# A change to a kernel

A Trainium2 kernel in Tile. Each change is traced through the code before it is run; then its result is given, and at the end why.

## The inputs

From the reference program:

~~~python
D_MODEL = 1024
BATCH = 1
SEQ = 256
DEPTH = 2
N_EVEN = (DEPTH + 1) // 2
N_ODD = DEPTH // 2
A_WIDTH = D_MODEL // 2
A_HEADS = 4
A_HEAD_DIM = A_WIDTH // A_HEADS
MLSTM_CHUNK = 128
CONV_WIDTH = 5
B_WIDTH = D_MODEL - A_WIDTH
B_GROUPS = 4
B_GROUP_DIM = B_WIDTH // B_GROUPS
SGU_CHUNK = 128
AB_IN = 4 * A_WIDTH + 4 * A_HEADS + 2 * B_WIDTH
C_HEADS = 16
C_NOPE = 64
C_ROPE = 32
C_V = 64
Q_LORA = 384
KV_LORA = 256
C_IN = Q_LORA + KV_LORA + C_ROPE
ROPE_BASE = 10000.0
Q_BLOCK = 128
D_FF = 4 * D_MODEL
EPS = 1e-6
DEPTH_2 = 1
N_HEADS = 16
HEAD_DIM = D_MODEL // N_HEADS
N_MIXERS = 2
CHUNK = 64
LEFT_CHUNKS = 8
BAND = (LEFT_CHUNKS + 1) * CHUNK
REL_CLIP = 128
N_REL = (CHUNK - 1) + REL_CLIP + 1
D_FF_2 = int(math.ceil(D_MODEL * 8 / 3 / 256) * 256)
N_A_LAYERS = (DEPTH_2 + N_MIXERS - 1) // N_MIXERS
RMS_EPS = 1e-6
_drawn_inputs = setup_inputs
def setup_inputs(seed=0):
    out = dict(first_inputs(seed))
    for name, value in second_inputs(seed + 1).items():
        if name != "x":
            out[name + "_2"] = value
    return out
def setup_inputs(seed=0):
    import zlib
    import numpy as np
    out = dict(_drawn_inputs(seed))
    spreads = {}
    factors = {'ab_norm': 2.903,
     'ab_head_g': 7.141,
     'ab_v_g': 7.022,
     'ab_bs': 7.614,
     'c_norm': 8.0,
     'c_q_g': 8.0,
     'c_kv_g': 8.0,
     'g_pre_mix_2': 3.263,
     'g_post_mix_2': 3.514,
     'g_pre_ffn_2': 3.67,
     'g_post_ffn_2': 4.847}
    for name, (base, spread) in spreads.items():
        noise = np.random.default_rng([zlib.crc32(name.encode()), seed]).standard_normal(out[name].shape)
        drawn = base * np.exp(spread * noise) if base else spread * noise
        out[name] = __import__('jax').numpy.asarray(drawn.astype(out[name].dtype))
    for name, factor in factors.items():
        out[name] = (out[name] * factor).astype(out[name].dtype)
    return out
~~~

## The kernel

This version passes the check below. Parts that the changes do not touch are left out, as marked.

~~~python
import math
from contextlib import ExitStack, nullcontext
import numpy as np
import concourse.bass as bass
import concourse.tile as tile
from concourse import mybir
from concourse._compat import with_exitstack
F32 = mybir.dt.float32
F32R = mybir.dt.float32r
BF16 = mybir.dt.bfloat16
I32 = mybir.dt.int32
AF = mybir.ActivationFunctionType
ALU = mybir.AluOpType
AX = mybir.AxisListType.X
P = 128
T = 256
D = 1024
KB = D // P
NH = 16
BLK = 16
DFF = 4096
DFF2 = 2816
EPS = 1e-6
# ... lines 24 to 30 stand in the diff
for _name, _w in (
    ("ab_norm", 8), ("c_norm", 8), ("ffn_norm0", 8), ("ffn_norm1", 8), ("final_norm", 8),
    ("g_pre_mix", 8), ("g_pre_ffn", 8),
    ("q_g", 3), ("kv_g", 2), ("conv", 40), ("head_g", 4), ("v_g", 4),
    ("freq", 1), ("sign", 1),
):
    _COLS[_name] = (_n, _w)
    _n += _w
NCOLS = _n
_TWO_PI = 2.0 * math.pi
def spread(ap, axis, n):
    shape = list(ap.shape)
    shape[axis] = n
    return ap.broadcast_to(shape)
def _parts(v, bits, n):
    out = []
    for _ in range(n):
# ... lines 48 to 50 left out
        out.append(p)
# ... lines 52 to 54 left out
PI_SAFE = float(np.nextafter(np.float32(math.pi), np.float32(0)))
ON_POOL = {"w_qk01": (1,), "w_qk23": (1,), "w_vb": (1,), "w_u": (1,), "w_oa": (1,), "w_ab_out": (1,),
           "w_cin": (2,), "w_uq": (1,), "w_uv": (0,), "w_c_out": (2, 3),
           "w1_1": (0, 1), "w_o2": (1, 2, 3)}
class Later:
    def __init__(self):
        self.now, self.q, self.n = 0.0, [], 0
    def __call__(self, dt, fn):
        self.n += 1
        self.q.append((self.now + dt, self.n, fn))
        self.q.sort(key=lambda e: e[:2])
    def tick(self, dt):
        self.now += dt
        while self.q and self.q[0][0] <= self.now:
            self.q.pop(0)[2]()
    def flush(self):
        while self.q:
            self.q.pop(0)[2]()
class Stream:
    RAW = 3
    BUFS = 4
    def __init__(self, tc, later, raw_pool, hl_pool, items, on_pool=()):
        nc = tc.nc
        self.tc, self.behind = tc, None
        self.on_pool = set(on_pool)
        self.nc, self.later, self.raw_pool, self.hl_pool, self.items = nc, later, raw_pool, hl_pool, items
        self.raw, self.hl, self.todo = {}, {}, {}
        self.n_dma = self.n_split = self.n_use = self.n_plan = 0
    def dma(self, parts=1, between=None):
# ... lines 84 to 89 left out
        for j in range(parts):
            s = slice(j * w // parts, (j + 1) * w // parts)
# ... lines 92 to 97 left out
    def split(self):
# ... lines 99 to 118 left out
        for n, s in enumerate(parts):
            steps.append(lambda s=s: h(s))
            steps.append(lambda s=s, last=n == len(parts) - 1: l(s, last))
        self.todo[i] = steps
    def step(self, i):
# ... lines 124 to 127 left out
        if self.todo[i]:
            self.todo[i].pop(0)()
# ... lines 130 to 133 left out
    def get(self):
        i = self.n_use
        self.n_plan = max(self.n_plan, i + 1)
        self.force(i)
        self.n_use += 1
        return self.hl.pop(i)
    def done(self, held=1, t=0.3):
        while self.n_plan < min(self.n_use + self.BUFS - held, len(self.items)):
            i = self.n_plan
            self.n_plan += 1
            for _ in range(2 * self.parts(i)):
                self.later(t, lambda i=i: self.step(i))
                t += 2.5 / self.parts(i)
@with_exitstack
def block_kernel(ctx, tc, a, out):
# ... lines 149 to 151 left out
    keep = ctx.enter_context(tc.tile_pool(name="keep", bufs=1))
    rawp = ctx.enter_context(tc.tile_pool(name="rawp", bufs=Stream.RAW))
    gap = ctx.enter_context(tc.tile_pool(name="gap", bufs=1))
    hlp = ctx.enter_context(tc.tile_pool(name="hlp", bufs=Stream.BUFS))
# ... lines 156 to 162 left out
    def mmt():
        return mm.tile([P, 512], F32, tag="mm", name="mm")
    def auxt():
        return aux.tile([P, 512], F32, tag="aux", name="aux")
    head = keep.tile([P, NCOLS + KB * T], F32, name="head")
    cols = head[:, 0:NCOLS]
    x = head[:, NCOLS:].rearrange("p (k t) -> p k t", k=KB)
    ident = keep.tile([P, P], F32, name="ident")
    ones = keep.tile([P, P], F32, name="ones")
    ones_r = keep.tile([P, P], F32R, name="ones_r")
    nhalf = keep.tile([P, 8], F32, name="nhalf")
    warm = keep.tile([P, 1], F32, name="warm")
    r_col = [keep.tile([P, 2], F32, name=f"r_col{i}") for i in range(2)]
    rbc = [keep.tile([P, T], F32, name=f"rbc{i}") for i in range(2)]
    s_acc = [keep.tile([P, T], F32, name=f"s_acc{i}") for i in range(2)]
    gfp = keep.tile([P, KB], F32, name="gfp")
    keep.tile([P, PAD_X], F32, name="pad_x")
# ... lines 180 to 192 stand in the diff
        if n == "w_cin":
            items[-1] = items[-1][:, 0:KB * P]
        on_pool += [first + i for i in ON_POOL.get(n, ())]
    later = Later()
    S = Stream(tc, later, rawp, hlp, items, on_pool)
    def load_x(k0, k1):
        c = slice(NCOLS + k0 * T if k0 else 0, NCOLS + k1 * T)
        nc.sync.dma_start(head[:, c], a["head"][:, c])
    parts = {0: (0, 1), 1: (1, 2), 2: (2, 4), 4: (4, 6), 6: (6, 8)}
    for i in range(2):
        S.dma(parts=4, between=lambda j, i=i: load_x(*parts[4 * i + j]) if 4 * i + j in parts else None)
    S.dma()
    dve.memset(ones, 1.0)
    pool.memset(nhalf, -0.5)
    pool.tensor_copy(ones_r, ones)
    ps = auxt()
    for _ in range(WARM_UP):
        pe.matmul(ps[:, 0:P], ones, ones, start=True, stop=True)
    act.activation(warm, ones[:, 0:1], AF.Exp)
    def sel(t, src, fill, base, cm, step, cmp):
        pool.affine_select(t, src, pattern=[[step, t.shape[-1]]], compare_op=cmp, fill=fill,
                           base=base, channel_multiplier=cm)
    sel(ident, ones, 0.0, 0, 1, -1, ALU.is_equal)
# ... lines 216 to 221 stand in the diff
    def per_k(t, n=KB):
        return [t[:, k] for k in range(n)]
    XH, XL = per_k(xh), per_k(xl)
    state = {}
    def split_x(k, src, scale):
        act.activation(xh[:, k], src, AF.Copy, scale=scale)
        dve.scalar_tensor_tensor(xl[:, k], src, scale, xh[:, k].bitcast(F32), op0=ALU.mult,
                                 op1=ALU.subtract)
    def split_lo(k, g):
        dve.scalar_tensor_tensor(xl[:, k], x[:, k], col(g, k), xh[:, k].bitcast(F32), op0=ALU.mult,
                                 op1=ALU.subtract)
    def stat(k, src, acc, last=KB - 1, scale=1.0):
        if k == 0:
            act.activation(acc, src, AF.Square, scale=scale)
        else:
            sq = tmp.tile([P, T], F32, tag="sq", name="sq", bufs=3)
            act.activation(sq, src, AF.Square, scale=scale)
            state["sum"] = (dve if k == last else pool).tensor_tensor(acc, acc, sq, op=ALU.add)
    def colsum(acc):
        ps = auxt()
        for tt in range(2):
            pe.matmul(ps[:, tt:tt + 1], acc[:, tt * P:(tt + 1) * P], ones[:, 0:1], start=True, stop=True)
        return ps[:, 0:2]
    def rsq(dst, ps, inv_n, eps=EPS):
        v = tmp.tile([P, 2], F32, tag="v2", name="v2")
        dve.tensor_scalar(v, ps, inv_n, eps, op0=ALU.mult, op1=ALU.add)
        pool.tensor_tensor(dst, v, nhalf[:, 0:2], op=ALU.pow)
    def diag(c2, scale=None):
        dg = tmp.tile([P, 2, 2, P], F32R, tag="dg", name="dg", bufs=2)
        for tt in range(2):
            c, h = c2[:, tt:tt + 1], dg[:, 0, tt]
            if scale is not None:
                cs = tmp.tile([P, 1], F32, tag="cs", name="cs")
                dve.tensor_scalar(cs, c, scale, None, op0=ALU.mult)
                c = cs
            dve.tensor_scalar(h, ident, c, None, op0=ALU.mult)
            dve.scalar_tensor_tensor(dg[:, 1, tt], ident, c, h.bitcast(F32), op0=ALU.mult, op1=ALU.subtract)
        return dg
    def spread_rows(dst, dg):
        ps = auxt()
        for i in range(2):
            pe.matmul(ps[:, 0:T], ones_r, dg[:, i].rearrange("p a b -> p (a b)"), start=i == 0, stop=i == 1)
        S.behind = act.activation(dst, ps[:, 0:T], AF.Copy)
    def bcast(dst, c2, scale=None, dt=0.0):
        dg = diag(c2, scale)
        if dt:
            later(dt, lambda: spread_rows(dst, dg))
        else:
            spread_rows(dst, dg)
    def thin(w, g):
        o = _COLS[g][0]
        ws = tmp.tile([P, T], F32, tag="rs", name="ws").rearrange("p (k c) -> p k c", k=KB)
        dve.tensor_tensor(ws, w, spread(cols[:, o:o + KB].unsqueeze(2), 2, 32), op=ALU.mult)
        ps = auxt()
# ... lines 276 to 279 left out
        later.tick(1.0)
        return ps[:, 0:T]
    def three(ps, wh, wl, h, l, start, stop):
        pe.matmul(ps, wh, h, start=start, stop=False)
        pe.matmul(ps, wh, l, start=False, stop=False)
        pe.matmul(ps, wl, h, start=False, stop=stop)
        later.tick(0.33)
    def tgemm(h, l, nk, nm, evac, group=2, bpc=BLK, lead=0, ks=None, pre=None, psums={}):
        m = 0
        if lead:
            nch = lead * nk // BLK
            chs = [S.get() for _ in range(nch)]
            pss = [None] * lead
            ks = ks or list(range(nk))
            for j, k in enumerate(ks):
                if pre and j in pre:
                    pre[j]()
                for i in range(lead):
                    if j == 0:
                        pss[i] = mmt()
                    c, b = divmod(i * nk + k, BLK)
                    wh, wl = chs[c]
                    s = slice(b * P, (b + 1) * P)
                    three(pss[i][:, 0:T], wh[:, s], wl[:, s], h[k], l[k], j == 0, j == nk - 1)
            for i in range(lead):
                evac(i, pss[i][:, 0:T].rearrange("p (a b) -> p a b", a=1))
            S.done()
            m = lead
        b = 0
        wh = wl = None
        while m < nm:
            g = min(group, nm - m)
            ps = psums.get(m, mmt)().rearrange("p (a b) -> p a b", a=2)
            for i in range(g):
                for k in range(nk):
                    if b == bpc:
                        S.done()
                        b = 0
                    if b == 0:
                        wh, wl = S.get()
                    s = slice(b * P, (b + 1) * P)
                    three(ps[:, i], wh[:, s], wl[:, s], h[k], l[k], k == 0, k == nk - 1)
                    b += 1
            evac(m, ps[:, 0:g])
            if b == bpc:
                S.done()
                b = 0
            m += g
        if b:
            S.done()
    def mgemm(h, l, nk, evac, per=4, apart=False, hook=None):
        pss = [mmt() for _ in range(2)]
        n = nk // per
        def part(tt, k, w):
            wh, wl = w
            s = slice(k % per * 512, (k % per + 1) * 512)
            ts = slice(tt * P, (tt + 1) * P)
# ... lines 337 to 360 left out
    def tgemm_tok(h, l, nk, evac, psum, hook=None):
        pss = [[psum() for _ in range(2)] for _ in range(2)]
        def part(tt, n, k, w):
            wh, wl = w
            ts, ns = slice(tt * P, (tt + 1) * P), slice((k % 2 * 2 + n) * 512, (k % 2 * 2 + n + 1) * 512)
# ... lines 366 to 383 left out
        S.done(held=2)
        for tt in range(2):
# ... lines 386 to 389 left out
    def residual(m, ps, acc, g):
        for i in range(ps.shape[1]):
            k = m + i
            dve.tensor_tensor(x[:, k], ps[:, i], x[:, k], op=ALU.add)
            stat(k, x[:, k], acc)
            split_x(k, x[:, k], col(g, k))
# ... lines 396 to 403 left out
    def ffn(acc_in, acc_out, g_next, extra=None, side=None):
        with tc.tile_pool(name="ffn", bufs=1) as fp:
# ... lines 406 to 426 left out
    with tc.tile_pool(name="ab", bufs=1) as ap:
# ... lines 428 to 504 left out
        def gates_scan():
# ... lines 506 to 508 left out
            for tt in range(2):
                ts = slice(tt * P, (tt + 1) * P)
# ... lines 511 to 516 left out
        def gates_tok():
            pm = auxt()
            for tt in range(2):
                ts = slice(tt * P, (tt + 1) * P)
# ... lines 521 to 539 left out
        def gates_E(hd):
# ... lines 541 to 545 left out
            for i in range(2):
                j = hd + i
                a0, a1 = a_t[:, 0, j:j + 1], a_t[:, 1, j:j + 1]
                if j < 4:
                    act.activation(E[:, j, 0:2], pm[:, i].rearrange("p (a b) -> p a b", a=2), AF.Exp, scale=-1.0,
                                   bias=a0)
                    act.activation(E[:, j, 2], pm[:, i, P:T], AF.Exp, scale=-1.0, bias=a1)
                else:
                    act.activation(E[:, j, 0], pm[:, i, 0:P], AF.Exp, scale=-1.0, bias=a0)
                    act.activation(E[:, j, 1:3], pm[:, i].rearrange("p (a b) -> p a b", a=2), AF.Exp, scale=-1.0,
                                   bias=a1)
# ... lines 557 to 584 left out
        with tc.tile_pool(name="mix", bufs=2) as mp:
# ... lines 586 to 596 left out
            def ml_scores(h):
# ... lines 598 to 601 left out
                sc = P ** -0.5
# ... lines 603 to 686 left out
            mctx = tc.manual_schedule(engines={mybir.EngineType.PE})
            mctx.__enter__()
            tgemm(XH, XL, KB, 4, qk_evac)
            tgemm(XH, XL, KB, 4, lambda m, ps: qk_evac(4 + m, ps))
# ... lines 691 to 696 left out
            mgemm(XH, XL, KB, vb_evac)
            mctx.__exit__(None, None, None)
# ... lines 699 to 701 left out
            tgemm(XH, XL, KB, 4, u_evac)
            yah = ap.tile([P, 2, 4, T], F32R, tag="E", name="yah")
            YH = per_k(yah[:, 0], 4) + per_k(ybh, 4)
            YL = per_k(yah[:, 1], 4) + per_k(ybl, 4)
# ... lines 706 to 710 left out
            tgemm(XH, XL, KB, 4, oa_evac)
            for h in range(2, 4):
                later((2.0, 2.7)[h - 2], lambda h=h: ha(h))
            tgemm(YH, YL, KB, 8, lambda m, ps: residual(m, ps, s_acc[1], "ffn_norm0"), lead=4,
                  ks=[4, 5, 6, 7, 0, 1, 2, 3])
        cpool.__exit__(None, None, None)
    def rope_tables(fp):
# ... lines 718 to 725 left out
        dve.tensor_scalar(nf, ang, 1.0 / _TWO_PI, MAGIC, op0=ALU.mult, op1=ALU.add)
        dve.tensor_scalar(nf, nf, MAGIC, None, op0=ALU.subtract)
        dve.tensor_scalar(nh, nf, 1.0 / 2048, MAGIC, op0=ALU.mult, op1=ALU.add)
        dve.tensor_scalar(nh, nh, MAGIC, 2048.0, op0=ALU.subtract, op1=ALU.mult)
        dve.tensor_tensor(nf, nf, nh, op=ALU.subtract)
        for c in PI_PARTS:
            for n_ in (nh, nf):
                dve.scalar_tensor_tensor(ang, n_, -c, ang, op0=ALU.mult, op1=ALU.add)
        dve.tensor_scalar(ang, ang, PI_SAFE, -PI_SAFE, op0=ALU.min, op1=ALU.max)
        act.activation(nf, ang, AF.Abs)
        dve.tensor_scalar(nf, nf, -1.0, math.pi / 2, op0=ALU.mult, op1=ALU.add)
        act.activation(sinT, ang, AF.Sin)
        act.activation(cosT, nf, AF.Sin)
        dve.tensor_scalar(sinT, sinT, col("sign", 0), None, op0=ALU.mult)
        act.activation(warm, cosT[:, 0:1], AF.Exp)
# ... lines 741 to 755 stand in the diff
        srq = ap.tile([P, 2], F32, name="srq")
        nsrq = ap.tile([P, 2], F32, name="nsrq")
        pst = {"kv": auxt(), "q": auxt()}
        wkr = mp.tile([P, KB, 32], F32, tag="wkr", name="wkr", bufs=1)
        act.dma_start(wkr, a["w_ckr"])
        def c_stat(key):
            for tt in range(2):
                pe.matmul(pst[key][:, tt:tt + 1], state[key][:, tt * P:(tt + 1) * P], ones[:, 0:1],
                          start=True, stop=True)
        def lat_rms(dst, key, n):
            c_stat(key)
            t = mp.tile([P, 2], F32, tag="lr", name="lr")
            dve.tensor_tensor(t, pst[key][:, 0:2], r2, op=ALU.mult)
            dve.tensor_scalar(t, t, 1.0 / n, EPS, op0=ALU.mult, op1=ALU.add)
            pool.tensor_tensor(t, t, nhalf[:, 0:2], op=ALU.pow)
            dve.tensor_tensor(dst, t, r_col[0], op=ALU.mult)
        def rq_chain():
            lat_rms(rq, "q", 384)
            pool.tensor_scalar(srq, rq, 96.0 ** -0.5, None, op0=ALU.mult)
# ... lines 775 to 799 stand in the diff
                    state[key] = sq
                else:
                    n = mp.tile([P, T], F32, tag="sqa", name="sqa", bufs=2)
# ... lines 803 to 925 stand in the diff
    def final_evac(m, ps, rb):
        for i in range(ps.shape[1]):
            k = m + i
            t = tmp.tile([P, T], F32, tag="rs", name="rs")
            dve.tensor_tensor(t, ps[:, i], rb, op=ALU.mult)
            dve.tensor_tensor(x[:, k], t, x[:, k], op=ALU.add)
            split_x(k, x[:, k], gfp[:, k:k + 1])
            stat(k, x[:, k], s_acc[0])
            stat(k, x[:, k], s_acc[1], scale=col("final_norm", k))
    ffn(s_acc[1], None, None, extra=final_evac)
    def post_norm(tt):
        v = tmp.tile([P, 1], F32, tag="v1", name="v1")
        dve.tensor_scalar(v, ss[:, tt, 0:1], ss[:, tt, 1:2], EPS, op0=ALU.add, op1=ALU.add)
        pool.tensor_tensor(r1[:, tt:tt + 1], v, nhalf[:, 0:1], op=ALU.pow)
    b2 = ctx.enter_context(tc.tile_pool(name="b2", bufs=1))
    xt = b2.tile([P, 2, D], F32, name="xt")
# ... lines 942 to 946 left out
    def row(i):
        t = b2.tile([P, D], F32, tag="row", name="row")
        act.dma_start(t, a["rows"][:, i].broadcast_to([P, D]))
        return t
    fin_row = row(0)
    def square(src, acc, scale):
        sq = tmp.tile([P, 512], BF16, tag="sq", name="junk", bufs=3)
        act.activation(sq, src, AF.Square, scale=scale, accum_out=acc)
    RD = D ** -0.5
    with tc.tile_pool(name="cra", bufs=1) as ap, tc.tile_pool(name="crt", bufs=2) as mp:
        LX = 383
        er = ap.tile([NH, LX + 192], F32, tag="v", name="er")
        ext, rel = er[:, 0:LX], er[:, LX:]
        B = ap.tile([P, NH, T], F32, name="B")
        act.dma_start(rel, a["rel_rev"])
        pool.tensor_copy(ext[:, 0:127], spread(rel[:, 0:1], 1, 127))
        pool.tensor_copy(ext[:, 127:319], rel)
        pool.tensor_copy(ext[:, 319:383], spread(rel[:, 191:192], 1, 64))
        dext = dram.tile([NH, LX], F32, name="dext")
        act.dma_start(dext, ext)
        for q in range(4):
            src = dext[:, 0:T]
            act.dma_start(B[32 * q:32 * q + 32], bass.AP(
                tensor=src.tensor, offset=src.offset + 127 - 32 * q - 31, ap=[[1, 32], [LX, NH], [1, T]]))
        qT = [ap.tile([P, T], F32, tag="q", name="qT", bufs=8) for _ in range(8)]
        kT = [ap.tile([P, T], F32, tag="k", name="kT", bufs=8) for _ in range(8)]
        v = ap.tile([P, 2, D], F32, tag="v", name="v")
        yh, yl = [None] * KB, [None] * KB
        R = ap.tile([P, 2], F32, name="R")
        def qk_chain():
            rf = r_col[0]
            c0, c1 = colsum(s_acc[0]), colsum(s_acc[1])
            rsq(rf, c0, 1.0 / D)
            t = mp.tile([P, 2], F32, tag="lr", name="lr")
            dve.tensor_tensor(t, rf, rf, op=ALU.mult)
            dve.tensor_tensor(t, t, c1, op=ALU.mult)
            rsq(R, t, 1.0 / D)
            dve.tensor_tensor(R, R, rf, op=ALU.mult)
            bcast(rbc[1], R, scale=0.125, dt=3.3)
            bcast(rbc[0], R, dt=4.3)
        def x_tok(tt, b):
            ps = auxt()
# ... lines 989 to 1009 left out
        tgemm(XH, XL, KB, 16, qk_out, lead=4, psums={4: auxt})
        st_p, st_t = {}, {}
        QS = (slice(0, P), slice(P, 3 * P))
        KS = (slice(0, P), slice(0, T))
        HALF = (slice(0, 64), slice(64, P))
        def sc(j):
            pss = [auxt(), auxt()]
            for qt in range(2):
                for i, rr in enumerate(HALF):
                    pe.matmul(pss[i][:, QS[qt]], qT[j][rr, qt * P:(qt + 1) * P], kT[j][rr, KS[qt]],
                              start=True, stop=True)
            later.tick(0.65)
            mx = mp.tile([P, 4], F32, tag="mx", name="mx", bufs=3)
            nm = mp.tile([P, 4], F32, tag="nm", name="nm", bufs=3)
            sm = mp.tile([P, 4], F32, tag="sm", name="sm", bufs=5)
            prs = []
            for i in range(2):
                pr = mp.tile([P, 3 * P], F32, tag="pr", name="pr", bufs=10)
                prs.append(pr)
                for qt in range(2):
                    c = 2 * i + qt
                    dve.tensor_tensor_reduce(pr[:, QS[qt]], pss[i][:, QS[qt]], B[:, 2 * j + i, P * (1 - qt):T],
                                             op0=ALU.add, op1=ALU.max, scale=1.0, scalar=-3.0e38,
                                             accum_out=mx[:, c:c + 1])
            dve.tensor_scalar(nm, mx, -1.0, None, op0=ALU.mult)
            for i in range(2):
                for qt in range(2):
                    c = 2 * i + qt
                    S.behind = act.activation(prs[i][:, QS[qt]], prs[i][:, QS[qt]], AF.Exp, bias=nm[:, c:c + 1],
                                              accum_out=sm[:, c:c + 1])
            st_p[j] = (prs, sm)
        def nrm(j):
            prs, sm = st_p[j]
            dve.reciprocal(sm, sm)
            for i in range(2):
                for qt in range(2):
                    c = 2 * i + qt
                    (pool if i else dve).tensor_scalar(prs[i][:, QS[qt]], prs[i][:, QS[qt]], sm[:, c:c + 1], None,
                                                       op0=ALU.mult)
        def tr(j):
            prs, sm = st_p.pop(j)
            st_t[j] = []
            for i in range(2):
                ps = auxt()
                for n in range(3):
                    pe.transpose(ps[:, n * P:(n + 1) * P], prs[i][:, n * P:(n + 1) * P], ident)
                pT = mp.tile([P, 3 * P], F32, tag="pT", name="pT", bufs=4)
                (act.activation(pT, ps[:, 0:3 * P], AF.Copy) if i else dve.tensor_copy(pT, ps[:, 0:3 * P]))
                st_t[j].append(pT)
            later.tick(0.65)
        def pv(j):
            pTs = st_t.pop(j)
            o = auxt()
            for kt in range(2):
                for i, rr in enumerate(HALF):
                    pe.matmul(o[rr, kt * P:T], v[:, kt, (2 * j + i) * 64:(2 * j + i + 1) * 64],
                              pTs[i][:, T * kt:T + P * kt], start=kt == 0, stop=kt == 1)
            later.tick(0.65)
            yh[j] = ap.tile([P, T], F32R, tag="q", name="yh", bufs=8)
            yl[j] = ap.tile([P, T], F32R, tag="k", name="yl", bufs=8)
            S.behind = act.activation(yh[j], o[:, 0:T], AF.Copy)
            dve.tensor_tensor(yl[j], o[:, 0:T], yh[j].bitcast(F32), op=ALU.subtract)
        def attend(s):
            for j in range(NH // 2):
                if s == 2 * j + 9:
                    pv(j)
            for j in range(NH // 2):
                if s == 2 * j + 7:
                    tr(j)
            for j in range(NH // 2):
                if s == 2 * j + 2:
                    nrm(j)
                if s == 2 * j:
                    sc(j)
        def v_evac(n):
            return lambda tt, ps: act.activation(v[:, tt, n * 512:(n + 1) * 512], ps, AF.Copy, scale=R[:, tt:tt + 1])
        mctx = tc.manual_schedule(engines={mybir.EngineType.PE})
        mctx.__enter__()
        mgemm(XH, XL, KB, v_evac(0), hook=attend)
        mgemm(XH, XL, KB, v_evac(1), hook=lambda k: attend(8 + k))
# ... lines 1090 to 1105 left out
        def x_feat(tt, b):
            ps = auxt()
            ts = slice(tt * P, (tt + 1) * P)
# ... lines 1109 to 1120 left out
        tgemm_tok(yh, yl, KB, wo_evac, mmt, hook=lambda s: attend(16 + s))
    with tc.tile_pool(name="swi", bufs=1) as ap, tc.tile_pool(name="swt", bufs=2) as mp:
# ... lines 1123 to 1140 left out
        def gu_feat(tt):
            ps = auxt()
            ts = slice(tt * P, (tt + 1) * P)
# ... lines 1144 to 1155 left out
        mgemm(XH, XL, KB, gate_tok, apart=True)
        mctx.__exit__(None, None, None)
        mgemm(XH, XL, KB, up_tok, apart=True)
        tgemm(XH, XL, KB, 2 * NF - 8, lambda m, ps: gu_out(4 + m // 2, ps[:, 0], ps[:, 1]))
        ffn_row = row(2)
        def down_evac(tt, n, ps):
            ns = slice(n * 512, (n + 1) * 512)
# ... lines 1163 to 1167 left out
            if n:
                for b in range(2):
                    bs = slice(b * 512, (b + 1) * 512)
                    y = ap.tile([P, 512], F32, tag="y", name="y", bufs=4)
                    dve.scalar_tensor_tensor(y, mg[:, tt, bs], r1[:, tt:tt + 1], xt[:, tt, bs],
                                             op0=ALU.mult, op1=ALU.add)
                    (nc.sync if b else act).dma_start(out[:, tt, bs], y)
        tgemm_tok(per_k(hh, NF), per_k(hl, NF), NF, down_evac, auxt)
def _blocks(w, bpc=BLK):
    k, m = w.shape
    b = w.reshape(k // P, P, m // P, P).transpose(2, 0, 1, 3).reshape(-1, P, P)
    n = b.shape[0] // bpc
    return np.ascontiguousarray(b.reshape(n, bpc, P, P).transpose(0, 2, 1, 3).reshape(n, P, bpc * P))
def _rows(w, per=4):
    k, m = w.shape
    b = w.reshape(k // P // per, per, P, m // 512, 512).transpose(3, 0, 2, 1, 4)
    return np.ascontiguousarray(b.reshape(-1, P, per * 512))
def _full(w):
    k, m = w.shape
    return np.ascontiguousarray(w.reshape(k // P // 2, 2, P, m).transpose(0, 2, 1, 3).reshape(-1, P, 2 * m))
def _flat(w):
    k, m = w.shape
    return np.ascontiguousarray(w.reshape(k // P, P, m).transpose(1, 0, 2).reshape(P, -1))
def _thin(w):
    o = np.zeros((P, KB, 32), w.dtype)
    o[:, :, :w.shape[1]] = w.reshape(KB, P, -1).transpose(1, 0, 2)
    return o
def _col(v):
    return v.reshape(-1, P).T
def _layout(i):
    f = np.float32
    i = {k: np.asarray(v) for k, v in i.items()}
    o = {}
    xt = i["x"][0].T.reshape(KB, P, T).transpose(1, 0, 2)
    o["pos"] = np.ascontiguousarray(i["positions"].astype(np.int32).reshape(1, T))
# ... lines 1203 to 1205 left out
    qkp = np.concatenate([np.r_[512 + h * P:512 + h * P + P, h * P:h * P + P] for h in range(4)])
    o["w_qk01"] = _blocks(w[:, :1024][:, qkp[:512]])
    o["w_qk23"] = _blocks(w[:, :1024][:, qkp[512:]])
    o["w_va"] = _rows(w[:, 1024:1536])
    o["w_oa"] = _blocks(w[:, 1536:2048])
    o["w_u"] = _blocks(w[:, 2064:2576])
    o["w_vb"] = _rows(w[:, 2576:3088])
    o["w_ab_out"] = _blocks(i["ab_w_out"][0])
    o["gate_b"] = np.ascontiguousarray(i["ab_gate_b"][0][gperm].reshape(1, 16))
    o["bs"] = np.ascontiguousarray(i["ab_bs"][0].reshape(1, 4, P))
    o["wsT"] = np.ascontiguousarray(i["ab_ws"][0].transpose(2, 0, 1))
    for l in range(2):
        o[f"w1_{l}"] = _blocks(i["ffn_w1"][l])
        o[f"w2_{l}"] = _blocks(i["ffn_w2"][l])
    w = i["c_w_in"][0]
    cin = np.concatenate([w[:, 384:640], w[:, 0:384]], axis=1)
    b = cin.reshape(KB, P, 5, P).transpose(2, 0, 1, 3).reshape(-1, P, P)
    b = np.concatenate([b, np.zeros((8, P, P), f)])
# ... lines 1224 to 1234 stand in the diff
    o["w_o2"] = _full(i["w_o_2"][0])
    gu = np.stack([i["w_gate_2"][0].reshape(D, -1, P), i["w_up_2"][0].reshape(D, -1, P)], axis=2)
    o["w_gu4"] = np.concatenate([_rows(i["w_gate_2"][0][:, :512]), _rows(i["w_up_2"][0][:, :512])])
    o["w_gu"] = _blocks(gu[:, 4:].reshape(D, 2 * DFF2 - 1024))
    o["w_down"] = _full(i["w_down_2"][0])
    o["rows"] = np.ascontiguousarray(np.stack([i["final_norm"], i["g_post_mix_2"][0], i["g_post_ffn_2"][0]])[None])
    o["rel_rev"] = np.ascontiguousarray(i["rel_bias_2"][0][:, ::-1])
    freq = (f(10000.0) ** (-np.arange(16, dtype=f) / f(16))).astype(f)
    sign = np.r_[-np.ones(16, f), np.ones(16, f)]
    parts = {
        "ab_norm": _col(i["ab_norm"][0]), "c_norm": _col(i["c_norm"][0]),
        "ffn_norm0": _col(i["ffn_norm"][0]), "ffn_norm1": _col(i["ffn_norm"][1]),
        "final_norm": _col(i["final_norm"]), "g_pre_mix": _col(i["g_pre_mix_2"][0]),
        "g_pre_ffn": _col(i["g_pre_ffn_2"][0]), "q_g": _col(i["c_q_g"][0]), "kv_g": _col(i["c_kv_g"][0]),
        "conv": i["ab_conv"][0][:, qkp].reshape(40, P).T, "head_g": _col(i["ab_head_g"][0]),
        "v_g": _col(i["ab_v_g"][0]), "freq": np.tile(freq, 8)[:, None], "sign": np.tile(sign, 4)[:, None],
    }
    o["head"] = np.ascontiguousarray(np.concatenate([parts[n] for n in _COLS] + [xt.reshape(P, -1)], axis=1).astype(f))
    return o
def _build(nc, arrays):
# ... lines 1255 to 1257 left out
    out = nc.dram_tensor("out_0_dram", (P, 2, D), F32, kind="ExternalOutput").ap()
    with tile.TileContext(nc, schedule_with_timeline_sim=True) as tc:
        block_kernel(tc, args, out)
def kernel(**inputs):
# ... lines 1262 to 1268 left out
    return np.ascontiguousarray(y.transpose(1, 0, 2)).reshape(1, T, D)
~~~

## The check

Each version is built for the chip and then run in the instruction-level simulator with its race detector on. The run must end, and the outputs must be finite and agree with the reference within bounds. A version can fail by a data race, a semaphore race, a deadlock, NaN or inf, wrong values, a read of memory that it has not written, or a refusal by the build. The simulator fills memory that was never written with NaN and refuses most reads of bytes that still belong to an earlier tile. Tile gives a tile its slot at its first write; tiles of one tag take their slots in the order in which the code first writes them, while other ready work may be reordered; a deadlock over slots is found when the kernel is built. The race detector takes semaphore waits and drains, with what follows from them, as order. Queue order serves between TensorE's matmuls and transposes, except in the row-tile case below; on another engine it does not order a compute instruction's write after an earlier compute instruction's read, whatever the distance. It also counts as data races, when nothing orders them, two engines on one PSUM bank and 32-partition quadrant, reads included; two matmuls from different row tiles of one tiling mode into one bank and quadrant; and two Pool instructions in which different Q7 cores both read or both write the same 16 partitions, the cores being counted from each operand's start partition. A wait on an engine's compute instruction covers its earlier compute instructions. Most reads of SBUF or PSUM bytes last written under another tensor's name are refused, padding included.

## Change 1, to the kernel above

~~~diff
--- before.py
+++ after.py
@@ -24,7 +24,7 @@
 BIG = 1.0e30
 AHEAD = 300
 PAD_X = 1216 // 4
-PAD_W = 4800 // 4
+PAD_W = 4800 // 4 - P
 WARM_UP = 8
 _COLS = {}
 _n = 0
@@ -180,13 +180,14 @@
     xh = keep.tile([P, KB, T], F32R, name="xh")
     xl = keep.tile([P, KB, T], F32R, name="xl")
     fold = gap.tile([P, 32], F32, name="fold")
+    fold4 = gap.tile([P, P], F32, name="fold4")
     cosT = gap.tile([P, T], F32, name="cosT")
     sinT = gap.tile([P, T], F32, name="sinT")
     gap.tile([P, PAD_W], F32, name="pad_w")
     items = []
     on_pool = []
     for n in ("w_va", "w_qk01", "w_qk23", "w_vb", "w_u", "w_oa", "w_ab_out", "w1_0", "w2_0", "w_cin",
-              "w_uq", "w_uk", "w_uv", "w_c_out", "w1_1", "w2_1", "w_qk2", "w_v2",
+              "w_uq", "w_uk", "w_uq2", "w_uv", "w_c_out", "w1_1", "w2_1", "w_qk2", "w_v2",
               "w_o2", "w_gu4", "w_gu", "w_down"):
         first = len(items)
         items += [a[n][i] for i in range(a[n].shape[0])]
@@ -216,6 +217,8 @@
     pool.tensor_tensor(fold, ident[:, 0:32], ident[:, 32:64], op=ALU.add)
     for i in range(2, 4):
         pool.tensor_tensor(fold, fold, ident[:, 32 * i:32 * i + 32], op=ALU.add)
+    for i in range(4):
+        pool.tensor_copy(fold4[:, 32 * i:32 * i + 32], fold)
     def col(name, j):
         o = _COLS[name][0] + j
         return cols[:, o:o + 1]
@@ -741,15 +744,16 @@
     ffn(s_acc[1], s_acc[0], "c_norm", side=(30.0, rope_tables))
     with tc.tile_pool(name="mla", bufs=1) as ap:
         mpc = tc.tile_pool(name="mlt", bufs=2)
-        mp = mpc.__enter__()
-        ckv = mp.tile([P, 2, T], F32, tag="ckv", name="ckv", bufs=1)
         ch = ap.tile([P, 5, T], F32R, name="ch")
         cl = ap.tile([P, 5, T], F32R, name="cl")
-        qT = ap.tile([96, NH, T], F32, name="qT")
-        kT = ap.tile([96, NH, T], F32, name="kT")
+        qn = [ap.tile([P, 2, T], F32, tag="q", name="qn", bufs=4) for _ in range(4)]
+        kn = [ap.tile([P, 2, T], F32, tag="k", name="kn", bufs=4) for _ in range(4)]
+        qr = ap.tile([P, 4, T], F32, name="qr")
+        kr = ap.tile([P, T], F32, name="kr")
         v = ap.tile([P, 2, D], F32, name="v")
-        yh = ap.tile([P, KB, T], F32R, name="yh")
-        yl = ap.tile([P, KB, T], F32R, name="yl")
+        yh, yl = [None] * KB, [None] * KB
+        pT_ = [ap.tile([P, 2, T], F32, name=f"pT{i}") for i in range(3)]
+        mp = mpc.__enter__()
         r2 = ap.tile([P, 2], F32, name="r2")
         rq = ap.tile([P, 2], F32, name="rq")
         rkv = ap.tile([P, 2], F32, name="rkv")
@@ -775,25 +779,16 @@
             pool.tensor_scalar(nsrq, rq, -(96.0 ** -0.5), None, op0=ALU.mult)
         def rkv_chain():
             lat_rms(rkv, "kv", 256)
-            bcast(rbc[1], rkv, dt=2.0)
-            later(2.1, kv_split)
-        def kv_split():
-            for j in range(2):
-                dve.tensor_tensor(ckv[:, j], ckv[:, j], rbc[1], op=ALU.mult)
-                act.activation(ch[:, j], ckv[:, j], AF.Copy)
-                dve.tensor_tensor(cl[:, j], ckv[:, j], ch[:, j].bitcast(F32), op=ALU.subtract)
+            bcast(rbc[1], rkv, dt=4.0)
         def c_evac(m, ps):
             for i in range(ps.shape[1]):
                 j = m + i
                 kv = j < 2
                 g = col("kv_g", j) if kv else col("q_g", j - 2)
                 sq = tmp.tile([P, T], F32, tag="sq", name="sq", bufs=3)
-                if kv:
-                    act.activation(ckv[:, j], ps[:, i], AF.Copy, scale=g)
-                else:
-                    act.activation(ch[:, j], ps[:, i], AF.Copy, scale=g)
-                    dve.scalar_tensor_tensor(cl[:, j], ps[:, i], g, ch[:, j].bitcast(F32), op0=ALU.mult,
-                                             op1=ALU.subtract)
+                act.activation(ch[:, j], ps[:, i], AF.Copy, scale=g)
+                dve.scalar_tensor_tensor(cl[:, j], ps[:, i], g, ch[:, j].bitcast(F32), op0=ALU.mult,
+                                         op1=ALU.subtract)
                 act.activation(sq, ps[:, i], AF.Square)
                 key = "kv" if kv else "q"
                 if j in (0, 2):
@@ -803,123 +798,197 @@
                     pool.tensor_tensor(n, state[key], sq, op=ALU.add)
                     state[key] = n
                 if j == 1:
-                    later(2.0, rkv_chain)
+                    later(3.7, rkv_chain)
                 if j == 4:
-                    later(3.5, rq_chain)
+                    later(6.0, rq_chain)
         def c_chain():
             rsq(r_col[0], colsum(s_acc[0]), 1.0 / D)
             dve.tensor_tensor(r2, r_col[0], r_col[0], op=ALU.mult)
             bcast(rbc[0], r_col[0], dt=2.5)
         later(3.3, c_chain)
         tgemm(XH, XL, KB, 5, c_evac, lead=4, psums={4: auxt})
+        SHUF = [(i + 16) % 32 for i in range(32)]
         kr4 = tmp.tile([P, T], F32, tag="rs", name="kr4")
+        mctx = tc.manual_schedule(engines={mybir.EngineType.PE})
+        mctx.__enter__()
         act.activation(kr4, thin(wkr, "c_norm"), AF.Copy)
-        pk = auxt()
-        pe.matmul(pk[0:32, 0:T], fold, kr4, start=True, stop=True)
-        SHUF = [(i + 16) % 32 for i in range(32)]
-        kr = mp.tile([32, T], F32, tag="kr", name="kr", bufs=1)
-        dve.tensor_tensor(kr, pk[0:32, 0:T], rbc[0][0:32], op=ALU.mult)
-        k2 = mp.tile([32, T], F32, tag="k2", name="k2", bufs=1)
-        dve.stream_shuffle(k2, kr, SHUF)
-        pool.tensor_tensor(kr, kr, cosT[0:32], op=ALU.mult)
-        dve.tensor_tensor(k2, k2, sinT[0:32], op=ALU.mult)
-        dve.tensor_tensor(kr, kr, k2, op=ALU.add)
-        nc.sync.dma_start(kT[64:96], spread(kr.unsqueeze(1), 1, NH))
-        def uq_evac(m, ps):
-            if m < 4:
-                for i in range(2):
-                    qs = mp.tile([P, T], F32, tag="qs", name="qs")
-                    q2 = mp.tile([P, T], F32, tag="q2", name="q2")
-                    act.activation(qs, ps[:, i], AF.Copy)
-                    dve.stream_shuffle(q2, qs, SHUF)
-                    pool.tensor_tensor(qs, qs, cosT, op=ALU.mult)
-                    dve.tensor_tensor(q2, q2, sinT, op=ALU.mult)
-                    for j in range(4):
-                        rr = slice(32 * j, 32 * j + 32)
-                        (dve if j < 2 else pool).tensor_tensor(qT[64:96, 4 * (m + i) + j], qs[rr], q2[rr], op=ALU.add)
-            else:
-                h = 2 * (m - 4)
-                q4 = qT[0:64, h:h + 4].rearrange("p (a b) t -> p a b t", b=2)
-                act.activation(q4[:, :, 0], ps[0:64], AF.Copy)
-                act.activation(q4[:, :, 1], ps[64:128], AF.Copy)
-        tgemm(per_k(ch, 5)[2:5], per_k(cl, 5)[2:5], 3, 12, uq_evac, bpc=12)
-        def uk_evac(m, ps):
-            h = 2 * m
-            k4 = kT[0:64, h:h + 4].rearrange("p (a b) t -> p a b t", b=2)
-            act.activation(k4[:, :, 0], ps[0:64], AF.Copy)
-            dve.tensor_copy(k4[:, :, 1], ps[64:128])
-        tgemm(per_k(ch, 5)[0:2], per_k(cl, 5)[0:2], 2, 8, uk_evac)
+        def key_rope():
+            pk = auxt()
+            pe.matmul(pk[:, 0:T], fold4, kr4, start=True, stop=True)
+            k2 = mp.tile([P, T], F32, tag="k2", name="k2", bufs=1)
+            dve.tensor_tensor(kr, pk[:, 0:T], rbc[0], op=ALU.mult)
+            dve.stream_shuffle(k2, kr, SHUF)
+            pool.tensor_tensor(kr, kr, cosT, op=ALU.mult)
+            dve.tensor_tensor(k2, k2, sinT, op=ALU.mult)
+            dve.tensor_tensor(kr, kr, k2, op=ALU.add)
+        def tiles(w, b0, h, l, nk, n):
+            ps = mmt().rearrange("p (a b) -> p a b", a=2)
+            wh, wl = w
+            for i in range(n):
+                for k in range(nk):
+                    s = slice((b0 + i * nk + k) * P, (b0 + i * nk + k + 1) * P)
+                    three(ps[:, i], wh[:, s], wl[:, s], h[k], l[k], k == 0, k == nk - 1)
+            return ps
+        CK, CL = per_k(ch, 5), per_k(cl, 5)
+        def q_rope(w, g):
+            ps = tiles(w, 6 * g, CK[2:5], CL[2:5], 3, 2)
+            qs = qr[:, 2 * g:2 * g + 2]
+            q2 = mp.tile([P, 2, T], F32, tag="q2", name="q2")
+            act.activation(qs, ps, AF.Copy)
+            for i in range(2):
+                dve.stream_shuffle(q2[:, i], qs[:, i], SHUF)
+                pool.tensor_tensor(qs[:, i], qs[:, i], cosT, op=ALU.mult)
+                dve.tensor_tensor(q2[:, i], q2[:, i], sinT, op=ALU.mult)
+                dve.tensor_tensor(qs[:, i], qs[:, i], q2[:, i], op=ALU.add)
+        def q_nope(w, g):
+            S.behind = act.activation(qn[g], tiles(w, 6 * (g % 2), CK[2:5], CL[2:5], 3, 2), AF.Copy)
+        def k_nope(w, g):
+            ps = tiles(w, 4 * g, CK[0:2], CL[0:2], 2, 2)
+            for i in range(2):
+                dve.tensor_tensor(kn[g][:, i], ps[:, i], rbc[1], op=ALU.mult)
+        def values(w, n, tt):
+            ts = slice(tt * P, (tt + 1) * P)
+            ps = mmt()
+            wh, wl = w
+            for k in range(2):
+                s = slice(k * D + n * 512, k * D + n * 512 + 512)
+                pe.matmul(ps, ch[:, k, ts], wh[:, s], start=k == 0, stop=False)
+                pe.matmul(ps, ch[:, k, ts], wl[:, s], start=False, stop=False)
+                pe.matmul(ps, cl[:, k, ts], wh[:, s], start=False, stop=k == 1)
+            later.tick(1.3)
+            act.activation(v[:, tt, n * 512:(n + 1) * 512], ps, AF.Copy, scale=rkv[:, tt:tt + 1])
+        w = S.get()
+        q_rope(w, 0)
+        key_rope()
+        q_rope(w, 1)
+        S.done()
+        w = S.get()
+        q_nope(w, 0)
+        q_nope(w, 1)
+        S.done()
+        wk = S.get()
+        k_nope(wk, 0)
+        k_nope(wk, 1)
         later.flush()
         mpc.__exit__(None, None, None)
         mpc = tc.tile_pool(name="mls", bufs=2)
         mp = mpc.__enter__()
         st_p, st_t = {}, {}
-        def sc(h):
-            ps = mmt().rearrange("p (a b) -> p a b", a=2)
+        HALF = (slice(0, 64), slice(64, P))
+        def sc(a):
+            pss = [auxt().rearrange("p (a b) -> p a b", a=2) for _ in range(4)]
+            for p in range(2):
+                for qt in range(2):
+                    for i, rr in enumerate(HALF):
+                        pe.matmul(pss[2 * p + i][:, qt], qn[a][rr, p, qt * P:(qt + 1) * P], kn[a][rr, p],
+                                  start=qt == 0, stop=False)
             for qt in range(2):
-                pe.matmul(ps[:, qt], qT[:, h, qt * P:(qt + 1) * P], kT[:, h], start=True, stop=True)
-            mx = mp.tile([P, 2], F32, tag="mx", name="mx", bufs=3)
-            sm = mp.tile([P, 2], F32, tag="sm", name="sm", bufs=4)
-            pr = mp.tile([P, 2, T], F32, tag="pr", name="pr", bufs=4)
-            dve.tensor_reduce(mx, ps, axis=AX, op=ALU.max)
-            dve.tensor_tensor(mx, mx, nsrq, op=ALU.mult)
-            for qt in range(2):
-                S.behind = act.activation(pr[:, qt], ps[:, qt], AF.Exp, scale=srq[:, qt:qt + 1],
-                                          bias=mx[:, qt:qt + 1], accum_out=sm[:, qt:qt + 1])
-            st_p[h] = (pr, sm)
-        def nrm(h):
-            pr, sm = st_p[h]
+                for i in range(4):
+                    rr = slice(32 * i, 32 * i + 32)
+                    pe.matmul(pss[i][:, qt], qr[rr, a, qt * P:(qt + 1) * P], kr[rr], start=False, stop=qt == 1)
+            later.tick(2.6)
+            for p in range(2):
+                mx = mp.tile([P, 2, 2], F32, tag="mx", name="mx", bufs=3)
+                sm = mp.tile([P, 2, 2], F32, tag="sm", name="sm", bufs=8)
+                prs = [mp.tile([P, 2, T], F32, tag="pr", name="pr", bufs=16) for _ in range(2)]
+                for i in range(2):
+                    dve.tensor_reduce(mx[:, i], pss[2 * p + i], axis=AX, op=ALU.max)
+                dve.tensor_tensor(mx, mx, spread(nsrq.unsqueeze(1), 1, 2), op=ALU.mult)
+                for i in range(2):
+                    for qt in range(2):
+                        S.behind = act.activation(prs[i][:, qt], pss[2 * p + i][:, qt], AF.Exp,
+                                                  scale=srq[:, qt:qt + 1], bias=mx[:, i, qt:qt + 1],
+                                                  accum_out=sm[:, i, qt:qt + 1])
+                st_p[2 * a + p] = (prs, sm)
+        def nrm(j):
+            prs, sm = st_p[j]
             dve.reciprocal(sm, sm)
-            for qt in range(2):
-                dve.tensor_scalar(pr[:, qt], pr[:, qt], sm[:, qt:qt + 1], None, op0=ALU.mult)
-        def tr(h):
-            pr, sm = st_p.pop(h)
-            ps = auxt().rearrange("p (a b) -> p a b", a=2)
+            for i in range(2):
+                for qt in range(2):
+                    (pool if i else dve).tensor_scalar(prs[i][:, qt], prs[i][:, qt], sm[:, i, qt:qt + 1], None,
+                                                       op0=ALU.mult)
+        def tr(j):
+            prs, sm = st_p.pop(j)
+            st_t[j] = []
+            for i in range(2):
+                ps = auxt().rearrange("p (a b) -> p a b", a=2)
+                for kt in range(2):
+                    for qt in range(2):
+                        pe.transpose(ps[:, kt, qt * P:(qt + 1) * P], prs[i][:, qt, kt * P:(kt + 1) * P], ident)
+                pT = pT_[(2 * j + i) % 3]
+                (act.activation(pT, ps, AF.Copy) if i else dve.tensor_copy(pT, ps))
+                st_t[j].append(pT)
+            later.tick(0.9)
+        def pv(j):
+            pTs = st_t.pop(j)
+            o = auxt()
             for kt in range(2):
-                for qt in range(2):
-                    pe.transpose(ps[:, kt, qt * P:(qt + 1) * P], pr[:, qt, kt * P:(kt + 1) * P], ident)
-            pT = mp.tile([P, 2, T], F32, tag="pT", name="pT", bufs=2)
-            (act.activation(pT, ps, AF.Copy) if h % 2 else dve.tensor_copy(pT, ps))
-            st_t[h] = pT
-        def pv(h):
-            pT = st_t.pop(h)
-            if h % 2 == 0:
-                state["o"] = auxt()
-            o = state["o"]
-            rr = slice(64 * (h % 2), 64 * (h % 2) + 64)
-            for kt in range(2):
-                pe.matmul(o[rr, 0:T], v[:, kt, h * 64:(h + 1) * 64], pT[:, kt], start=kt == 0, stop=kt == 1)
-            if h % 2:
-                j = h // 2
-                act.activation(yh[:, j], o[:, 0:T], AF.Copy)
-                dve.tensor_tensor(yl[:, j], o[:, 0:T], yh[:, j].bitcast(F32), op=ALU.subtract)
-        def attend(i):
-            if 0 <= i - 3 < NH:
-                tr(i - 3)
-            if 0 <= i - 4 < NH:
-                pv(i - 4)
-            if 0 <= i - 1 < NH:
-                nrm(i - 1)
-            if i < NH:
-                sc(i)
-        wh, wl = S.get()
-        for n in range(2):
-            for tt in range(2):
-                ts = slice(tt * P, (tt + 1) * P)
-                ps = auxt()
-                for k in range(2):
-                    s = slice(k * D + n * 512, k * D + n * 512 + 512)
-                    pe.matmul(ps, ch[:, k, ts], wh[:, s], start=k == 0, stop=False)
-                    pe.matmul(ps, ch[:, k, ts], wl[:, s], start=False, stop=False)
-                    pe.matmul(ps, cl[:, k, ts], wh[:, s], start=False, stop=k == 1)
-                act.activation(v[:, tt, n * 512:(n + 1) * 512], ps, AF.Copy)
-                if n + tt:
-                    attend(n + n * tt + (1 - n) * (tt - 1))
+                for i, rr in enumerate(HALF):
+                    pe.matmul(o[rr, 0:T], v[:, kt, (2 * j + i) * 64:(2 * j + i + 1) * 64], pTs[i][:, kt],
+                              start=kt == 0, stop=kt == 1)
+            later.tick(0.9)
+            if j % 2 == 0:
+                state["yh"] = ap.tile([P, 2, T], F32R, tag="q", name="yh", bufs=4)
+                state["yl"] = ap.tile([P, 2, T], F32R, tag="k", name="yl", bufs=4)
+            yh[j], yl[j] = state["yh"][:, j % 2], state["yl"][:, j % 2]
+            S.behind = act.activation(yh[j], o[:, 0:T], AF.Copy)
+            dve.tensor_tensor(yl[j], o[:, 0:T], yh[j].bitcast(F32), op=ALU.subtract)
+        sc(0)
+        wv = S.get()
+        values(wv, 0, 0)
+        nrm(0)
+        nrm(1)
+        sc(1)
+        values(wv, 0, 1)
+        w = S.get()
+        nrm(2)
+        nrm(3)
+        q_nope(w, 2)
+        k_nope(wk, 2)
+        k_nope(wk, 3)
+        S.done(held=3)
+        sc(2)
+        values(wv, 1, 0)
+        q_nope(w, 3)
+        S.done(held=2)
+        nrm(4)
+        nrm(5)
+        sc(3)
+        tr(0)
+        values(wv, 1, 1)
         S.done()
-        for i in range(3, NH):
-            attend(i)
-        tgemm(per_k(yh), per_k(yl), KB, 8, lambda m, ps: residual(m, ps, s_acc[1], "ffn_norm1"), lead=4,
-              pre={0: lambda: attend(16), 1: lambda: attend(17), 3: lambda: attend(18), 5: lambda: attend(19)})
+        nrm(6)
+        nrm(7)
+        pv(0)
+        tr(1)
+        pss = [mmt().rearrange("p (a b) -> p a b", a=2) for _ in range(4)]
+        def c_out(w, m, k):
+            wh, wl = w
+            s = slice((k % 2 * KB + m) * P, (k % 2 * KB + m + 1) * P)
+            three(pss[m // 2][:, m % 2], wh[:, s], wl[:, s], yh[k], yl[k], k == 0 and m % 2 == 0,
+                  k == KB - 1 and m % 2 == 1)
+        for k in range(6):
+            if k % 2 == 0:
+                w = S.get()
+            for n in range(2):
+                if n:
+                    (tr(k + 2) if k + 2 < 8 else None)
+                else:
+                    pv(k + 1)
+                for m in range(4 * n, 4 * n + 4):
+                    c_out(w, m, k)
+            if k % 2:
+                S.done()
+        w = S.get()
+        for g in range(4):
+            if g == 0:
+                pv(7)
+            for m in (2 * g, 2 * g + 1):
+                for k in (6, 7):
+                    c_out(w, m, k)
+            residual(2 * g, pss[g], s_acc[1], "ffn_norm1")
+        S.done()
+        mctx.__exit__(None, None, None)
         mpc.__exit__(None, None, None)
     o1, o2 = _COLS["final_norm"][0], _COLS["g_pre_mix"][0]
     dve.tensor_tensor(gfp, cols[:, o1:o1 + 8], cols[:, o2:o2 + 8], op=ALU.mult)
@@ -1224,11 +1293,12 @@
     o["w_cin"] = np.ascontiguousarray(b.reshape(3, BLK, P, P).transpose(0, 2, 1, 3).reshape(3, P, BLK * P))
     o["w_ckr"] = _thin(w[:, 640:672])
     w = i["c_w_uq"][0].reshape(384, NH, 96)
-    o["w_uq"] = _blocks(np.concatenate([w[:, :, 64:].reshape(384, 512), w[:, :, :64].reshape(384, 1024)], axis=1), 12)
+    uq = _blocks(np.concatenate([w[:, :, 64:].reshape(384, 512), w[:, :, :64].reshape(384, 1024)], axis=1), 12)
+    o["w_uq"], o["w_uq2"] = np.ascontiguousarray(uq[:2]), np.ascontiguousarray(uq[2:])
     w = i["c_w_ukv"][0].reshape(256, NH, 128)
     o["w_uk"] = _blocks(w[:, :, :64].reshape(256, 1024))
     o["w_uv"] = _flat(w[:, :, 64:].reshape(256, 1024))[None]
-    o["w_c_out"] = _blocks(i["c_w_out"][0])
+    o["w_c_out"] = _full(i["c_w_out"][0])
     w = i["w_qkv_2"][0]
     o["w_qk2"] = _blocks(w[:, :2048])
     o["w_v2"] = _rows(w[:, 2048:])
~~~

### Trace

1. Inventory.
- `PAD_W` loses 128 floats and `fold4` [P,P] F32 is added to the same pool `gap`, so that pool's total is unchanged.
- `"w_uq2"` enters the item list between `"w_uk"` and `"w_uv"`.
- `fold4` is filled by four Pool copies.
- The mla pool gets `qn`, `kn` (tags q, k, four slots each), `qr`, `kr`, three `pT_` tiles and late `yh`, `yl` on tags q and k. `ckv`, `qT` and `kT` go.
- `kv_split` goes. `c_evac` splits kv like q. The `later` delays become 3.7, 4.0 and 6.0.
- PE goes under `manual_schedule`. `key_rope`, `tiles`, `q_rope`, `q_nope`, `k_nope` and `values` are new. `sc`, `nrm`, `tr` and `pv` now work in pairs or quads, with four aux banks per `sc`.
- The output projection becomes k-outer in four mm banks.
- Host: `w_uq` is cut into `uq[:2]` and `uq[2:]`, and `w_c_out` uses `_full`.

2. Host shapes. `uq` has 1536/128 = 12 column tiles times 3 k blocks = 36 blocks, at 12 per chunk: 3 chunks of width 1536. `w_uq` takes two of them (rope, then nope tiles 0-3) and `w_uq2` takes one (nope tiles 4-7). `w_uk` has 16 blocks, one chunk of 2048. `w_uv` is `_flat(...)[None]`, one chunk of 2·1024 = 2048. `_full` of c_out gives four chunks of 2048, so `ON_POOL` (2, 3) stays in range. `ON_POOL` for `w_uq` is (1,), also in range.

3. `fold4`. Column block i equals `fold`, so `pe.matmul(pk[:, 0:T], fold4, kr4)` puts the 32 rope rows in each quadrant. The shuffle works inside 32 partitions, and `cosT`, `sinT` are full height. The copies come after the last add into `fold`, and Tile orders the reads behind it. This closes.

4. Does `k_nope` read `rbc[1]` before its spread is issued? Let t0 be the evacuation of the four lead tiles. `rkv_chain` is due at t0+3.7. The fifth tile ticks 8·0.33 = 2.64, and `thin` ticks at least 1.0, giving 3.64. The first `three` of `q_rope(w, 0)` reaches 3.97 and fires the chain, so the spread is due at 7.97. `q_rope` 0 and 1 end at 7.60, and `q_nope(w, 0)` runs to 9.58, firing the spread and also `rq_chain` (2.64+6.0 = 8.64). `k_nope(wk, 0)` starts near 11.56, so the broadcast precedes it.

5. Slots of `sqa`, two of them: n for j=1, j=3 and j=4. The third needs the first released, and its reader `c_stat("kv")` is now issued after `c_evac(4)`, where before it fired at 2.0 < 2.64. Does that close a cycle? `c_stat("kv")` needs the first n and, in PE order, `thin` and one `three` of `q_rope`. Those read `ch`, `cl`, `ws`, `x` and weights, none of which comes from the third n. The waiting Pool add can be passed by other ready work, so no cycle shows in the printed lines.

6. PSUM rules in `sc`. Bank `pss[2 * p + i]` gets 64-row tile i twice. The qt=0 matmul has start and clears the bank's bits; the qt=1 matmul lacks start and overwrites its clear columns. Then 32-row tile i writes `pss[i]` with start=False. Each bank sees one row tile per mode. Heads: nope index 4a+2p+i, and rope partition block i of `qr[:, a]` is head 4a+i, the same bank index. The numbers agree. The Trainium skill gives the clear-then-overwrite idiom for disjoint columns.

7. Scores' tiles. `pr` has 16 slots and 4·4 = 16 tiles. `sm` has 8 for 8. `pT_[(2 * j + i) % 3]` is rewritten by `tr(j+1)` only after `pv(j)` in code order: tr(0), pv(0), tr(1), pv(1), tr(2), ..., pv(6), tr(7), pv(7). `yh` pairs reuse q slots after `sc(3)`, which precedes `pv(0)`.

8. The stream's order. `get` does `i = self.n_use`, increments it and returns `self.hl.pop(i)`, so items come strictly in list order: uq[0], uq[1], uk, uq2, uv, c_out. Do the consumers ask in that order? The gets run as follows:
- `w = S.get()` then `q_rope(w, 0)`: uq[0].
- `w = S.get()` then `q_nope(w, 0)`: uq[1].
- `wk = S.get()`: uk.
- after `sc(0)`, `wv = S.get()`: the next item is `w_uq2`, not `w_uv`.
- after `values(wv, 0, 1)`, `w = S.get()`: `w_uv`, which goes to `q_nope(w, 2)`.

The two are swapped. Nothing printed renames or skips items: the list loop is `items += [a[n][i] ...]`, and `w_uq2` is one chunk.

9. Consequence in `values(wv, 0, 0)`, with wv 1536 wide. k=0 reads 0:512 and k=1 reads 1024:1536, both in range but query weights where value weights belong. `values(wv, 1, 0)` has k=0 at 512:1024 and k=1 at `k * D + n * 512` = 1536 to 2048. The item ends at 1536, so those 512 columns of `wh` and `wl` are never written for it.

10. What form does that take? The lines that shape the raw and split tiles are left out. If the slot tile is a full 2048 wide, the matmul reads a tail that this tile never wrote and whose bytes belong to an earlier chunk, such as c_in or another 2048-wide one. If it is 1536 wide, the access runs past the tile, which a slice check may refuse at build. In neither case can the run reach the output comparison through legal reads.

11. `q_nope(w, 2)` reads blocks 0-5 and `q_nope(w, 3)` blocks 6-11 of `w_uv`: in range, wrong numbers. Even without the overrun, `v` and the queries of heads 8 to 15 would be wrong.

12. Output projection. `c_out` slices `(k % 2 * KB + m) * P`, at most 15·128+128 = 2048, matching `_full`. Start falls on k=0, m even. The odd m half has clear bits and overwrites. For g=0 to 3 the last stop comes at k=7, m odd. This part closes.

13. Weighing. The swapped order of `w_uq2` and `w_uv` is certain on every schedule. Its first illegal effect is the read of columns 1536:2048 of a 1536-wide chunk in `values(wv, 1, 0)`, met before any output is compared. The forecast is a read of unwritten or foreign bytes, or out of bounds. A refusal by the build is the next likeliest form, and plain wrong values come after that.

Verdict before the run: it reads memory that it has not written, or goes out of bounds (chance of passing: 3 in 100).

### Result

The version read memory that it had not written, or went out of bounds.

~~~text
RuntimeError: Attempt to read data for sbuf tensor whi_3964 (id: 402) accessed memory that's potentially conflicting with
  - whi_3390 (line 105, id: 335)
~~~

## Trying a fix

Step 8 found the swap, and steps 9 and 10 the read: `whi_3964` (id 402) is likely the 1536-wide `w_uq2` chunk taken as `wv`, its tail still holding bytes of `whi_3390` (id 335, line 105). The item list must follow the order of the gets.

~~~diff
--- before.py
+++ after.py
@@ -188,5 +188,5 @@
     on_pool = []
     for n in ("w_va", "w_qk01", "w_qk23", "w_vb", "w_u", "w_oa", "w_ab_out", "w1_0", "w2_0", "w_cin",
-              "w_uq", "w_uk", "w_uq2", "w_uv", "w_c_out", "w1_1", "w2_1", "w_qk2", "w_v2",
+              "w_uq", "w_uk", "w_uv", "w_uq2", "w_c_out", "w1_1", "w2_1", "w_qk2", "w_v2",
               "w_o2", "w_gu4", "w_gu", "w_down"):
         first = len(items)
~~~

`values` now reads the 2048-wide `w_uv` up to column 2048, and `q_nope` 2 and 3 read the twelve blocks of `w_uq2`. The item count, the four slots and the `held` counts stay; `ON_POOL` follows names. `w_uk`, `w_uv` and `w_uq2` still overlap in three slots. The remaining risk is a race or a wrong value later in the rewritten attention that the early stop hid; the printed index arithmetic there agrees, so a pass is likely. Chance of passing: 87 in 100.

The patched version passed the check.

The run confirms that putting `"w_uv"` before `"w_uq2"` suffices; the patched version was not run on a chip. The patch cures the fault and adds no wait. It gives up no part of the change, whose gets stay as written. Another place to mend is the gets: `w = S.get()` could stand ahead of `wv = S.get()` with the list unchanged; that was not run. Which chunk owned the foreign tail stays unproved, since the allocation lines are left out.

## Why change 1 failed

The deciding rule, refusal of bytes that still belong to an earlier tile, comes from the check's text; that chunks go out by position comes from `Stream.get`. Before the change `w_uq`, `w_uk` and `w_uv` were both listed and taken in that order. A chip would be harmed too (not run): `values` would multiply by query weights and stale bytes, and heads 8 to 15 would take their no-position queries from value weights.

The trace in hindsight. The forecast was right, by the true cause. Steps 8 and 9 decided it, and both hold. Step 10 rested on left-out tile shapes and kept a build refusal open; the message settles that the build went through and the read met another tile's bytes. Step 5 found no cycle in the printed lines only; the patched version's pass settles that doubt for the build.

To carry over. When a change adds an item to a stream consumed by position, or moves a `get`, write the item list beside the calls in execution order and compare each chunk's width with the largest index its consumer forms.
